# A change to a kernel

A Trainium2 kernel in Tile. Each change is traced through the code before it is run; then its result is given, and at the end why.

## The inputs

From the reference program:

~~~python
D_MODEL = 1024
BATCH = 1
SEQ = 512
DEPTH = 1
GRID_W = 64
CTX_LEN = 256
HEAD_DIM = 64
A_HEADS = 4
A_KV_HEADS = 2
A_WIDTH = A_HEADS * HEAD_DIM
A_KV_WIDTH = A_KV_HEADS * HEAD_DIM
HY_WIDTH = 256
HY_ORDER = 2
HY_IN = (HY_ORDER + 1) * HY_WIDTH
HY_BANDS = 16
HY_EMB_DIM = 1 + 2 * HY_BANDS
HY_HIDDEN = 64
HY_FILTER_CH = 2 * HY_ORDER * HY_WIDTH
HY_FAST_DECAY = 0.3
HY_SLOW_DECAY = 1.5
HY_TARGET = 1e-2
D_HEADS = 4
D_VALUE_DIM = 2 * HEAD_DIM
D_WIDTH = D_HEADS * D_VALUE_DIM
D_QK_WIDTH = D_HEADS * 2 * HEAD_DIM
MIX_WIDTH = A_WIDTH + HY_WIDTH + D_WIDTH
IN_SPLITS = (A_WIDTH, A_WIDTH + A_KV_WIDTH, A_WIDTH + 2 * A_KV_WIDTH, A_WIDTH + 2 * A_KV_WIDTH + HY_IN, A_WIDTH + 2 * A_KV_WIDTH + HY_IN + D_QK_WIDTH, A_WIDTH + 2 * A_KV_WIDTH + HY_IN + 2 * D_QK_WIDTH)
IN_WIDTH = A_WIDTH + 2 * A_KV_WIDTH + HY_IN + 2 * D_QK_WIDTH + D_WIDTH
D_FF = 2816
ROPE_THETA = 10000.0
Q_BLOCK = 128
EPS = 1e-6
kernel_name = 'hybrid_parallel_heads_flow_block'
~~~

The reference program's inputs, by name, type and shape:

~~~text
x: float32 [1, 512, 1024]
c: float32 [1, 1024]
ctx: float32 [1, 256, 1024]
c_ctx: float32 [1024]
norm1_g: float32 [1, 1024]
norm2_g: float32 [1, 1024]
w_mod: float32 [1, 1024, 6144]
b_mod: float32 [1, 6144]
w_in: float32 [1, 1024, 2816]
qn_a: float32 [1, 64]
kn_a: float32 [1, 64]
qn_d: float32 [1, 64]
kn_d: float32 [1, 64]
lam_q1: float32 [1, 64]
lam_k1: float32 [1, 64]
lam_q2: float32 [1, 64]
lam_k2: float32 [1, 64]
hy_conv_w: float32 [1, 3, 768]
hy_conv_b: float32 [1, 768]
hy_fw1: float32 [1, 33, 64]
hy_fb1: float32 [1, 64]
hy_fw2: float32 [1, 64, 64]
hy_fb2: float32 [1, 64]
hy_fw3: float32 [1, 64, 1024]
hy_fb3: float32 [1, 1024]
hy_freq: float32 [1, 64]
hy_bias: float32 [1, 2, 256]
g_out: float32 [1, 1024]
w_out: float32 [1, 1024, 1024]
w_up: float32 [1, 1024, 5632]
ffn_conv_w: float32 [1, 3, 2816]
ffn_conv_b: float32 [1, 2816]
w_down: float32 [1, 2816, 1024]
~~~

## The kernel

This version passes the check below. Parts that the changes do not touch are left out, as marked.

~~~python
import math
import numpy as np
import concourse.bass as bass
import concourse.tile as tile
from concourse import mybir
F32 = mybir.dt.float32
F32R = mybir.dt.float32r
AF = mybir.ActivationFunctionType
ALU = mybir.AluOpType
AX = mybir.AxisListType
PSUM = bass.MemoryType.PSUM
NOSYNC = mybir.DependencyInfo(mybir.DependencyClass.NoSync, mybir.DependencyReason.DATA)
P = 128
POOL_COMBINE = lambda tt: True
WO_LO = "ppppvvvv"
D_C, D_T, D_V = 1, 3, 5
LATE = 16
WO_AT = (24, 26, 28)
TAIL = (2, 0, 0, 0, 0, 0, 7, 0, 0, 2)
EVAC_A = lambda c, hh: True
D = 1024
T = 512
TC = 256
NK = D // P
FF = 2816
NFF = FF // P
EPS = 1e-6
LAM_INIT = 0.8 - 0.6 * math.exp(-0.3 * 0)
QK_SCALE = 64 ** -0.5
C_C, C_CC, C_N1, C_N2, C_HW, C_HB, C_GO, C_BM, C_FB1, C_FB2, C_FREQ, C_LAM, C_BS, NCOL = (
    0, 8, 16, 24, 32, 50, 56, 64, 96, 97, 98, 99, 103, 119)
def block_kernel(tc, x, ctxt, small, ffs, wmod1, wmod2, whyd, wqkvd, woutd, wupd, wdownd,
                 fw1d, fw2d, fw3d, hbiasd, gains, identd, zTd, decayd, dftd, coefd, roped, out, dbg=None):
    nc = tc.nc
    V, S, G, T_ = nc.vector, nc.scalar, nc.gpsimd, nc.tensor
    dma = nc.sync.dma_start
    def pool(name, bufs=1, side="left", space=None):
        kw = dict(name=name, bufs=bufs, reuse_waits="tile")
        if space is not None:
            kw["space"] = space
        else:
            kw["side"] = side
        cm = tc.tile_pool(**kw)
        p = cm.__enter__()
        p_close[id(p)] = cm
        return p
    p_close = {}
    def close(p):
        p_close.pop(id(p)).__exit__(None, None, None)
    def f(ap):
        return ap.bitcast(F32)
    def hi_of(dst, src, eng):
        if eng == "a":
            return S.copy(dst, src)
        elif eng == "v":
            V.tensor_copy(dst, src)
        else:
            G.tensor_scalar(dst, src, 1.0, 0.0, ALU.mult, ALU.add)
    def lo_of(dst, src, hi, eng):
        e = V if eng == "v" else G
        return e.tensor_tensor(dst, src, f(hi), ALU.subtract)
    def mm3(o, ah, al, bh, bl, start, stop):
        i0 = T_.matmul(o, ah, bh, start=start, stop=False)
        T_.matmul(o, ah, bl, start=False, stop=False)
        return i0, T_.matmul(o, al, bh, start=False, stop=stop)
    class Bank:
        def __init__(self, tile_):
            self.t, self.last = tile_, None
        def mm3(self, o, ah, al, bh, bl, stop):
            i0, i1 = mm3(o, ah, al, bh, bl, self.last is None, stop)
            if self.last is not None:
                tc.add_manual_dep(i0.ins, self.last.ins.name, NOSYNC, reason="order in the bank")
            self.last = i1
    cst = pool("cst")
    wp = pool("wp")
# ... lines 76 to 80 left out
    def pa(name):
        return psB.tile([P, 512], F32, tag="a", bufs=3, name=name)
    def pt(name):
        return psB.tile([P, 512], F32, tag="t", bufs=3, name=name)
    def pp(name):
        return psB.tile([P, 512], F32, tag="p", bufs=2, name=name)
    def big(name, shape=(P, 1024)):
        t = tmp.tile([P, 1024], F32, tag="b", bufs=4, name=name)
        return t
    class Stream:
        def __init__(self, pl, units, heng, leng, rb=3, hb=2, tag="w", rpl=None):
            self.pl, self.units, self.heng, self.leng = pl, units, heng, leng
            self.rb, self.hb, self.tag = rb, hb, tag
            self.rpl, self.rtag = (rpl, "wr") if rpl is not None else (pl, tag + "r")
            self.raw, self.split = {}, {}
        def load(self, i):
            if i < len(self.units) and i not in self.raw:
                r = self.rpl.tile([P, 1024], F32, tag=self.rtag, bufs=self.rb, name=f"{self.tag}r{i}")
                dma(r, self.units[i])
                self.raw[i] = r
        def prep(self, i):
            if i < len(self.units) and i not in self.split:
                self.load(i)
                r = self.raw[i]
                h = self.pl.tile([P, 1024], F32R, tag=self.tag + "h", bufs=self.hb, name=f"{self.tag}h{i}")
                l = self.pl.tile([P, 1024], F32R, tag=self.tag + "l", bufs=self.hb, name=f"{self.tag}l{i}")
                hi_of(h, r, self.heng(i))
                lo_of(l, r, h, self.leng(i))
                self.split[i] = (h, l)
        def get(self, i, ahead=None):
            a = self.hb if ahead is None else ahead
            for j in range(i, i + a):
                self.prep(j)
            for j in range(i + a, i + a + self.rb - 1):
                self.load(j)
            return self.split[i]
    fil = pool("fil", side="right")
    fil1 = pool("fil1", side="right")
    smA = fil1.tile([NCOL, P], F32, name="smA")
    dma(smA, small)
    ident = cst.tile([P, P], F32, name="ident")
    dma(ident, identd)
    zT = fil1.tile([33, T], F32, name="zT")
    dma(zT, zTd)
    fw1 = fil1.tile([33, 64], F32, name="fw1")
    dma(fw1, fw1d)
    rowt = [fil.tile([2, 512], F32, tag="rows", bufs=1, name=f"rows{n}") for n in range(3)]
    mraw = {}
    def mod1_load(*units):
        for i in units:
            mraw[i] = raw1.tile([P, 1024], F32, tag="r", bufs=7, name=f"mraw{i}")
            ins = dma(mraw[i], wmod1[i])
        return ins
    def mod1_spare(i, pl, nm, shape):
        r = pl.tile(shape, F32, tag=nm, bufs=1, name=f"mraw{i}")
        r2 = r.rearrange("p a c -> p (a c)")
        for j in range(r2.shape[1] // 1024):
            mraw[i + j] = r2[:, j * 1024:(j + 1) * 1024]
            dma(mraw[i + j], wmod1[i + j])
    mod1_load(4)
    fw2 = fil1.tile([P, 64], F32, name="fw2")
# ... lines 142 to 144 left out
    fw3 = fil1.tile([65, 1024], F32, name="fw3")
    dma(fw3, fw3d)
    mod1_load(6)
    decay = fil1.tile([P, 4, 256], F32, name="decay")
    dma(decay, decayd.rearrange("(a p) c -> p a c", p=P))
    hbias = fil.tile([1, 512], F32, name="hbias")
# ... lines 151 to 153 left out
    ones = cst.tile([P, P], F32, name="ones")
    V.memset(ones, 1.0)
    epsc = cst.tile([P, 1], F32, name="epsc")
    V.memset(epsc, EPS)
    mhalf = cst.tile([P, 64], F32, name="mhalf")
    V.memset(mhalf, -0.5)
    def rstd_of(o, ss, n, k):
        G.tensor_scalar(o, ss, 1.0 / n, EPS, ALU.mult, ALU.add)
        G.tensor_tensor(o, o, mhalf[:, :k], ALU.pow)
    cols = cst.tile([P, NCOL], F32, name="cols")
    t0 = pt("smAT")
    T_.transpose(t0[:, :NCOL], smA, ident[:NCOL, :NCOL])
    V.tensor_copy(cols, t0[:, :NCOL])
    sv = cst.tile([P, 16], F32, name="sv")
    S.activation(sv, cols[:, C_C:C_C + 16], AF.Silu)
    scol = cst.tile([P, 8, 2], F32, name="scol")
    for v in range(2):
        V.tensor_copy(scol[:, :, v], sv[:, 8 * v:8 * v + 8])
    TWO_PI = 2.0 * math.pi
# ... lines 173 to 175 left out
    MAGIC = 1.5 * 2.0 ** 23
    PI_LO = 3.1415925
    def ftmp(name):
        return fil.tile([P, 512], F32, tag="tmp", bufs=9, name=name)
    def sin_layer(dst, ps, bcol, name):
        ar, kk = ftmp(name + "a")[:, :256], ftmp(name + "k")[:, :256]
        V.tensor_scalar(ar, ps, cols[:, bcol:bcol + 1], cols[:, C_FREQ:C_FREQ + 1], ALU.add, ALU.mult)
        V.tensor_scalar(kk, ar, 1.0 / TWO_PI, MAGIC, ALU.mult, ALU.add)
        V.tensor_scalar(kk, kk, -MAGIC, None, ALU.add)
        for cw in (CW1, CW2, CW3):
            V.scalar_tensor_tensor(ar, kk, -cw, ar, ALU.mult, ALU.add)
        ins = V.tensor_scalar(ar, ar, PI_LO, -PI_LO, ALU.min, ALU.max)
        for o, i in dst:
            S.activation(o, ar[i], AF.Sin)
        return ins
    mps = pp("modc")
    def mod1_columns(n):
        for i in range(4):
            c = 8 + 8 * n + 2 * i
            T_.matmul(mps[:, c:c + 2], rowt[n][:, i * P:(i + 1) * P], ident[0:2, 0:2], start=True, stop=True)
    def mod1_steps():
        for n in range(3):
            t0 = pt(f"mod{n}")
            for k in range(8):
                w = mraw[4 + 4 * n + k // 2]
                T_.matmul(t0[0:2], scol[:, k], w[:, (k % 2) * 512:(k % 2 + 1) * 512], start=k == 0, stop=k == 7)
                if k == 1 and n:
                    mod1_columns(n - 1)
                if k == 7:
                    S.copy(rowt[n], t0[0:2])
                yield
    macc = [raw1.tile([P, 512], F32, name=f"mac{v}") for v in range(2)]
    def shift_step(u):
        for k in (2 * u, 2 * u + 1):
            r = mraw[u][:, (k % 2) * 512:(k % 2 + 1) * 512]
            for v in range(2):
                w = sv[:, 8 * v + k:8 * v + k + 1]
                if k == 0:
                    V.tensor_scalar(macc[v], r, w, None, ALU.mult)
                else:
                    ins = V.scalar_tensor_tensor(macc[v], r, w, macc[v], ALU.mult, ALU.add)
        return ins
    def shift_sums():
        for i in range(4):
            for v in range(2):
                T_.matmul(mps[:, 2 * i + v:2 * i + v + 1], macc[v][:, i * P:(i + 1) * P], ones[:, 0:1],
                          start=True, stop=True)
    mod1_run = mod1_steps()
    def mod1(n):
        for _ in range(n):
            next(mod1_run, None)
    dft = {}
    names = ("ce", "se", "co", "so", "ceT", "seT")
    def load_dft(g):
        pl, tg, bf = (raw1, "r", 7) if g < 2 else (wp, "wr", 3)
        stage = pl.tile([P, 1024], F32, tag=tg, bufs=bf, name=f"dft_{g}")
        st = stage.rearrange("p (m a f) -> p m a f", m=2, a=2)
        dma(st, dftd[2 * g:2 * g + 2].rearrange("m (a p) f -> p m a f", p=P))
        h = dfp.tile([P, 2, 2, 256], F32R, name=f"dfh{g}")
        l = dfp.tile([P, 2, 2, 256], F32R, name=f"dfl{g}")
        hi_of(h, st, "a")
        lo_of(l, st, h, "p")
        for j in range(2):
            dft[names[2 * g + j]] = (h[:, j], l[:, j])
    ss = cst.tile([P, 6], F32, name="ss1")
    sx = cst.tile([P, 2, 6], F32, name="sx1")
    rs = cst.tile([P, 6], F32, name="rs1")
    xn = {}
    def normalise(a):
        xo = big(f"xo{a}")
        dma(xo, x[a * P:(a + 1) * P, :] if a < 4 else ctxt[(a - 4) * P:(a - 3) * P, :])
        for j in range(2):
            junk = ftmp(f"xs{a}{j}") if a < 4 else hm_of(f"xs{a}{j}")
            S.activation(junk, xo[:, j * 512:(j + 1) * 512], AF.Square, accum_out=sx[:, j, a:a + 1])
        G.tensor_tensor(ss[:, a:a + 1], sx[:, 0, a:a + 1], sx[:, 1, a:a + 1], ALU.add)
        rstd_of(rs[:, a:a + 1], ss[:, a:a + 1], D, 1)
        G.tensor_scalar(xo, xo, rs[:, a:a + 1], 0.0, ALU.mult, ALU.add)
        xn[a] = xo
    A14 = dfp.tile([P, 5, 512], F32, name="A14")
    A2 = dfp.tile([P, 4, 512], F32, name="A2")
    coef = dfp.tile([P, 4, 6], F32, name="coef")
    rn = dfp.tile([P, 512], F32, name="rn")
    last = [None] * 6
    fold = {"s": {}, "d": {}}
    def fold_of(kind, i):
        src = sd[:, :, "sd".index(kind)]
        for nm, op, e in (("p", ALU.add, V), ("m", ALU.subtract, G if i else V)):
            o = ftmp(f"fp{kind}{nm}{i}")
            e.tensor_tensor(o, src[:, i], src[:, i + 2], op)
            h = fop.tile([P, 512], F32R, tag=f"fh{nm}{i}", bufs=1, name=f"fh{kind}{nm}{i}")
            l = fop.tile([P, 512], F32R, tag=f"fl{nm}{i}", bufs=1, name=f"fl{kind}{nm}{i}")
            last[0] = hi_of(h, o, "a")
            last[1] = lo_of(l, o, h, "v" if kind == "s" or nm == "p" else "p")
            fold[kind][nm, i] = (h, l)
    def transform(o, mat, m, src, parts=(1, 0)):
        mh, ml = dft[mat]
        for i in parts:
            h, l = src(i)
            mm3(o, mh[:, i, m * P:(m + 1) * P], ml[:, i, m * P:(m + 1) * P], h, l, i == 1, i == 0)
    spec = {}
    def spectrum(kind, mt, parts=(1, 0)):
# ... lines 277 to 292 left out
    def transposed(grp, dh, dl, v, hm_tile):
        n = len(grp) * P
        for k in range(NK):
            t0 = pt(f"xT{v}{k}")
            for j, a in enumerate(grp):
                T_.transpose(t0[:, j * P:(j + 1) * P], xn[a][:, k * P:(k + 1) * P], ident)
            hm = hm_tile(f"hm{v}{k}")
            if k % 2:
                last[2] = V.tensor_scalar(hm[:, :n], t0[:, :n], gs1[:, v, k:k + 1], modc[:, k, v:v + 1], ALU.mult, ALU.add)
            else:
                S.activation(hm[:, :n], t0[:, :n], AF.Identity, scale=gs1[:, v, k:k + 1], bias=modc[:, k, v:v + 1])
            last[3] = hi_of(dh[:, k], hm[:, :n], "a")
            last[4 + k % 2] = lo_of(dl[:, k], hm[:, :n], dh[:, k], "p" if k % 2 else "v")
            yield
    order = tc.manual_schedule(engines={mybir.EngineType.PE})
    order.__enter__()
    lower, upper = slice(0, 64), slice(64, P)
    t0 = pa("f1")
    for h_, sl in ((0, lower), (1, upper)):
        T_.matmul(t0[sl, :256], fw1, zT[:, h_ * 256:(h_ + 1) * 256], start=True, stop=True)
    h1 = fil1.tile([P, 256], F32, name="h1")
    sin_layer([(h1, slice(0, P))], t0[:, :256], C_FB1, "s1")
    mod1(2)
    h2 = fil1.tile([65, T], F32, name="h2")
    V.memset(h2[64:65], 1.0)
    t0 = pa("f2")
    for sl in (lower, upper):
        T_.matmul(t0[sl, :256], fw2[sl], h1[sl], start=True, stop=True)
    ins = sin_layer([(h2[0:64, :256], lower), (h2[0:64, 256:], upper)], t0[:, :256], C_FB2, "s2")
    mod1(4)
# ... lines 323 to 330 left out
    sd = fil.tile([P, 4, 2, 512], F32, name="sd")
    hf0 = fil.tile([P, 512], F32, name="hf0")
    l1 = pp("l1")
    hsum = {}
    def filter_part(a):
        hf, habs = [], []
        for d in range(2):
            t0 = pa(f"f3_{a}{d}")
            T_.matmul(t0, h2[:, a * P:(a + 1) * P], fw3[:, d * 512:(d + 1) * 512], start=True, stop=True)
            hf.append(hf0 if a == 0 and d == 0 else ftmp(f"hf{a}{d}"))
            V.tensor_tensor(hf[d].rearrange("p (o c) -> p o c", o=2), t0.rearrange("p (o c) -> p o c", o=2),
                            decay[:, a:a + 1, :].broadcast_to([P, 2, 256]), ALU.mult)
# ... lines 343 to 349 left out
    def filter_norm(n):
        T_.matmul(l1, ones, hsum[aorder[n]], start=n == 0, stop=n == 3)
    for n, a in enumerate(aorder):
        filter_part(a)
        if n < 3:
# ... lines 355 to 371 left out
    nrm = fil.tile([P, 512], F32, name="nrm")
    S.activation(nrm, l1, AF.Identity, bias=epsc)
    with tc.issue_after(last[0].ins):
        for a in (0, 1):
            normalise(a)
        mod1_load(12, 13)
        for a in (2, 3):
            normalise(a)
    loaded = mod1_load(14, 15)
    spectrum("s", 0, (1,))
# ... lines 382 to 398 left out
    modc = cst.tile([P, 16, 2], F32, name="modc")
    mv = mps[:, :32].rearrange("p (i v) -> p i v", v=2)
    V.tensor_tensor(modc, mv, cols[:, C_BS:C_BS + 16].unsqueeze(2).broadcast_to([P, 16, 2]), ALU.add)
    gs1 = cst.tile([P, 2, 8], F32, name="gs1")
# ... lines 403 to 406 left out
    hTh = hTp.tile([P, NK, T], F32R, name="hTh")
    hTl = hTp.tile([P, NK, T], F32R, name="hTl")
    hm_of = lambda name: tmp.tile([P, 512], F32, tag="hm", bufs=2, name=name)
    tr = transposed((0, 1, 2, 3), hTh, hTl, 0, ftmp)
    for n in range(NK):
        next(tr)
        if n in (1, 3, 5):
            spectrum("d", (n + 1) // 2)
    order.__exit__(None, None, None)
    hT_end = last[3], last[5]
    with tc.issue_after(last[2].ins):
# ... lines 418 to 421 left out
    cTh = cTp.tile([P, NK, TC], F32R, name="cTh")
    cTl = cTp.tile([P, NK, TC], F32R, name="cTl")
    hyp = pool("hyp", side="right")
    yhn = qk.tile([P, 4, 256], F32, tag="yhn", bufs=1, name="yhn")
    pmh = hyp.tile([P, 4, 256], F32R, tag="pmh", bufs=1, name="pmh1")
    pml = hyp.tile([P, 4, 256], F32R, tag="pml", bufs=1, name="pml1")
    xg = [hyp.tile([P, 4, 256], F32, name=f"xg{i}") for i in range(2)]
# ... lines 429 to 431 left out
    for u in range(6):
        wh, wl = shy.get(u)
        if u == 2:
            load_dft(2)
        wh, wl = (w.rearrange("p (k c) -> p k c", k=NK) for w in (wh, wl))
        part, ct = u // 2, u % 2
        o = pa(f"hy{u}")
        for k in range(NK):
            mm3(o, wh[:, k], wl[:, k], hTh[:, k], hTl[:, k], k == 0, k == NK - 1)
        ut = hyp.tile([P, T], F32, tag="ut", bufs=2, name=f"ut{u}")
# ... lines 442 to 445 left out
        fo = hyp.tile([P, T], F32, tag="fo", bufs=1, name=f"ufo{u}")
# ... lines 447 to 453 left out
        t0 = pt(f"hyT{u}")
# ... lines 455 to 469 left out
    def conv(order, pmh, pml):
        oc = slice(order * 256, (order + 1) * 256)
        PM = {"P": Bank(pp(f"P{order}")), "M": Bank(pp(f"M{order}"))}
        for mt in range(4):
# ... lines 474 to 480 left out
            t1 = hyp.tile([P, 2, 256], F32, tag="t1", bufs=2, name=f"t1{order}{mt}")
            t2 = hyp.tile([P, 2, 256], F32, tag="t2", bufs=2, name=f"t2{order}{mt}")
# ... lines 483 to 486 left out
            yh_ = hyp.tile([P, 2, 256], F32R, tag="yh", bufs=2, name=f"yh{order}{mt}")
            yl_ = hyp.tile([P, 2, 256], F32R, tag="yl", bufs=2, name=f"yl{order}{mt}")
# ... lines 489 to 496 left out
        ms = hyp.tile([P, 512], F32, tag="t1", bufs=2, name=f"ms{order}")
# ... lines 498 to 500 left out
        for a, op, e in ((0, ALU.add, V), (2, ALU.subtract, G)):
            t = hyp.tile([P, 512], F32, tag="t2", bufs=2, name=f"pm{order}{a}")
            V.tensor_tensor(t, PM["P"].t, ms, op)
# ... lines 504 to 506 left out
    pmh2 = hyp.tile([P, 4, 256], F32R, tag="pmh", bufs=1, name="pmh2")
    pml2 = hyp.tile([P, 4, 256], F32R, tag="pml", bufs=1, name="pml2")
    fl = lambda t, a: t[:, a:a + 2].rearrange("p a c -> p (a c)")
    for a, op in ((0, ALU.add), (2, ALU.subtract)):
        t = hyp.tile([P, 512], F32, tag="t2", bufs=2, name=f"zf{a}")
# ... lines 512 to 515 left out
    ssh = cst.tile([P, 4], F32, name="ssh")
    for a in range(4):
        t = hyp.tile([P, 512], F32, tag="t1", bufs=2, name=f"yhsq{a}")
        S.activation(t[:, :256], yhn[:, a], AF.Square, accum_out=ssh[:, a:a + 1])
    rsh = cst.tile([P, 4], F32, name="rsh")
# ... lines 521 to 528 left out
    qd = qk.tile([P, 4, 512], F32, tag="qd", bufs=1, name="qd")
    qa = qk.tile([P, 4, 256], F32, tag="qa", bufs=1, name="qa")
    kd = [vy.tile([P, 6, 256], F32, tag=f"kd{i}", bufs=1, name=f"kd{i}") for i in range(2)]
    ka = vy.tile([P, 6, P], F32, name="ka")
    gbc = tmp.tile([P, 4, 64], F32, name="gbc")
    for i in range(4):
        dma(gbc[:, i, :], gains[i:i + 1, :].broadcast_to([P, 64]))
    rope = tmp.tile([P, 2, 4, 64], F32, name="rope")
    dma(rope, roped.rearrange("s (a p) d -> p s a d", p=P))
    def tables(i):
        a = tmp.tile([P, 4, 64], F32, tag="cg", bufs=2, name=f"cg{i}")
        b = tmp.tile([P, 4, 64], F32, tag="sg", bufs=2, name=f"sg{i}")
        gb = gbc[:, i:i + 1, :].broadcast_to([P, 4, 64])
        with tc.issue_after(hT_end[1].ins):
            G.tensor_tensor(a, rope[:, 0], gb, ALU.mult)
            G.tensor_tensor(b, rope[:, 1], gb, ALU.mult)
        return a, b
    QADD = G
    def y_tile(name):
        return yp.tile([P, 2, T], F32R, tag="y", bufs=8, name=name)
    def rows_of(t, n):
        return t.rearrange("p a c -> p (a c)")[:, :n]
    def stack_q(name, tiles, ps, early, res):
        t0 = ps("qT" + name)
        for tt in range(4):
            T_.transpose(t0[:, tt * P:(tt + 1) * P], tiles(tt), ident)
        if early:
            qhl, qs = y_tile("qhl" + name), y_tile("qs" + name)
        else:
            qhl = att.tile([P, 2, T], F32R, tag="qhl", bufs=1, name="qhl" + name)
            qs = att.tile([P, 2, T], F32R, tag="qs", bufs=2, name="qs" + name)
        qh, ql = qhl[:, 0], qhl[:, 1]
        hi_of(qh, t0, "a")
        yield
        lo_of(ql, t0, qh, "v")
        dma(f(qs[0:64, 0]), f(qh[0:64]))
        dma(f(qs[64:P, 0]), f(ql[0:64]))
# ... lines 566 to 569 left out
    def stack_k(name, tiles, ps, early, res):
        if early:
            kh, kl, *ks = (rows_of(y_tile(f"{n}{name}"), 768) for n in ("kh", "kl", "ks0", "ks1"))
        else:
            kh = att.tile([P, 768], F32R, tag="kh", bufs=1, name="kh" + name)
            kl = att.tile([P, 768], F32R, tag="kl", bufs=2, name="kl" + name)
            ks = att.tile([P, 2, 768], F32R, tag="ks", bufs=2, name="ks" + name)
            ks = [ks[:, 0], ks[:, 1]]
        for half in range(2):
            t0 = ps(f"kT{half}" + name)
            for i in range(3):
                T_.transpose(t0[:, i * P:(i + 1) * P], tiles(3 * half + i), ident)
            sl = slice(half * 384, half * 384 + 384)
            hi_of(kh[:, sl], t0[:, :384], "a")
            yield
            lo_of(kl[:, sl], t0[:, :384], kh[:, sl], "v")
            if half:
                for j in range(2):
                    for half in range(2):
                        dma(f(ks[j][64 * half:64 * half + 64]), f(kh[64 * j:64 * j + 64]))
                res["k"] = ks, kl
            yield
    jobs = [("d", h) for h in range(4)] + [("a", b) for b in range(2)]
    prepared = [{} for _ in jobs]
    def prepare(i, ps, early=False):
        kind, h = jobs[i]
        if kind == "d":
            yield from stack_q(f"d{h}", lambda tt: qd[:, tt, h * P:(h + 1) * P], ps, early, prepared[i])
            yield from stack_k(f"d{h}", lambda kt: kd[h // 2][:, kt, (h % 2) * P:(h % 2 + 1) * P], ps, early, prepared[i])
        else:
            yield from stack_q(f"a{h}", lambda tt: qa[:, tt, h * P:(h + 1) * P], ps, early, prepared[i])
            if h == 0:
                yield from stack_k("a", lambda kt: ka[:, kt], ps, early, prepared[i])
            else:
                prepared[i]["k"] = prepared[i - 1]["k"]
    nlam = cst.tile([P, 1], F32, name="nlam")
    lp = cst.tile([P, 4], F32, name="lp")
    V.tensor_tensor(lp[:, 0:1], cols[:, C_LAM:C_LAM + 1], cols[:, C_LAM + 1:C_LAM + 2], ALU.mult)
    V.tensor_tensor(lp[:, 1:2], cols[:, C_LAM + 2:C_LAM + 3], cols[:, C_LAM + 3:C_LAM + 4], ALU.mult)
    t0 = pt("lamps")
    T_.matmul(t0[:, :2], ones, lp[:, 0:2], start=True, stop=True)
    V.tensor_copy(lp[:, 0:2], t0[:, :2])
    V.memset(lp[:, 2:4], math.e)
# ... lines 613 to 617 left out
    mcol = cst.tile([P, 4, 8], F32, name="mcol")
    m2s = {"n": 0, "pl": m2, "end": 3 * NK}
    def mod2_step():
        if "due" in m2s:
# ... lines 622 to 625 left out
        m2s["n"] = n + 1
        g, k = n // NK, n % NK
        r = m2s["pl"].tile([P, D], F32, tag="mr", bufs=2, name=f"mraw{g}{k}")
        dma(r, wmod2[g, k])
        if k == 0:
            m2s["a"] = m2s["pl"].tile([P, D], F32, tag="ma", bufs=1, name=f"macc{g}")
            V.tensor_scalar(m2s["a"], r, sv[:, 0:1], None, ALU.mult)
        else:
            V.scalar_tensor_tensor(m2s["a"], r, sv[:, k:k + 1], m2s["a"], ALU.mult, ALU.add)
        if k == NK - 1:
            def due(a=m2s["a"]):
                t0 = m2s["ps"](f"mc{g}")
                for i in range(NK):
                    T_.matmul(t0[:, 2 * i:2 * i + 2], a[:, i * P:(i + 1) * P], ones[:, 0:2], start=True, stop=True)
                V.tensor_tensor(mcol[:, g], t0[:, 0:16:2], cols[:, C_BM + 8 * g:C_BM + 8 * g + 8], ALU.add)
            m2s["due"] = due
    m2s["ps"] = pt
# ... lines 643 to 647 left out
    for ci, ch in enumerate(corder):
# ... lines 649 to 654 left out
        for u in range(2):
            for _ in range(MOD2[ci]):
                mod2_step()
            wh, wl = squ.get(2 * ci + u)
            wh, wl = (w.rearrange("p (k c) -> p k c", k=4) for w in (wh, wl))
            for b, bank in enumerate(banks):
                th, tl = (hTh, hTl) if b < 2 else (cTh, cTl)
                for j in range(2):
                    tt = (2 * b + j) if b < 2 else j
                    sl = slice(tt * P, (tt + 1) * P)
                    for kk in range(4):
                        k = 4 * u + kk
                        bank.mm3(bank.t[:, j * 256:(j + 1) * 256], th[:, k, sl], tl[:, k, sl], wh[:, kk], wl[:, kk],
                                 j == 1 and k == NK - 1)
        for b, bank in enumerate(banks):
            bank = bank.t
# ... lines 671 to 674 left out
            if ch in (0, 1, 2, 3, 4, 5):
# ... lines 676 to 679 left out
                src = bv[:, :, :ngr, :]
                if ti not in tabs:
                    tabs[ti] = tables(ti)
                t512 = lambda nm: big(f"{nm}{ch}{b}")[:, :2 * ngr * 64].rearrange("p (j g d) -> p j g d", j=2, g=ngr)
                sq = t512("sq")
                S.activation(sq, src, AF.Square)
                s8 = tmp.tile([P, 2, ngr], F32, tag="s8", bufs=2, name=f"s8{ch}{b}")
                V.tensor_reduce(s8, sq, AX.X, ALU.add)
                r8 = tmp.tile([P, 2, ngr], F32, tag="r8", bufs=2, name=f"r8{ch}{b}")
# ... lines 689 to 713 left out
            if ch == 5:
                if b == 0:
                    for i in range(2):
                        t = vy.tile([P, 6, P], F32, name=f"va{i}")
                        G.memset(t, 0.0)
                        Vt.append(t)
                for i in range(2):
                    cs = slice(128 + 64 * i, 192 + 64 * i)
                    S.copy(Vt[i][:, kt0:kt0 + 2, 64 * i:64 * i + 64], b2[:, :, cs])
            if ch >= 6:
                if b == 0:
                    Vt += [vy.tile([P, 6, P], F32, tag=f"vd{ch}{i}", bufs=1, name=f"vd{ch}{i}") for i in range(2)]
                for i in range(2):
                    t = Vt[2 + 2 * (ch - 6) + i]
                    cs = slice(i * P, (i + 1) * P)
                    hi_of(t[:, kt0:kt0 + 2, :], b2[:, :, cs], "v" if i else "a")
    while m2s["n"] < m2s["end"] or "due" in m2s:
        mod2_step()
    close(m2)
# ... lines 733 to 736 left out
    psC = pool("psC", space=PSUM)
    att = pool("att")
    def ps_y(name):
        return psC.tile([P, 512], F32, tag="y", bufs=1, name=name)
    def ps_t(name):
        return psC.tile([P, 512], F32, tag="t", bufs=3, name=name)
    def ps_s(name):
        return psC.tile([P, 1024], F32, tag="s", bufs=2, name=name)
    def scores(name, qs, ks, kl, j, tt):
        s = ps_s("s" + name)
        ql = qs[:, j, tt * P:(tt + 1) * P]
        hr = slice(64 * j, 64 * j + 64)
        for c0, c1 in ((0, 512), (512, 768)):
            T_.matmul(s[:, c0:c1], ql, ks[j][:, c0:c1], start=True, stop=False)
            T_.matmul(s[:, c0:c1], qs[hr, j, tt * P:(tt + 1) * P], kl[hr, c0:c1], start=False, stop=True)
        return s
    def exp_of(name, s, stat):
        mx = att.tile([P, 1], F32, tag="mx", bufs=4, name="mx" + name)
        V.tensor_reduce(mx, s[:, :768], AX.X, ALU.max, negate=True)
        p_ = att.tile([P, 768], F32, tag="p", bufs=8, name="p" + name)
        S.activation(p_, s[:, :768], AF.Exp, bias=mx, scale=1.0, accum_out=stat)
        return p_
    va_split = []
    def split_va():
        for j in range(2):
            t = vy.tile([P, 2, 6, P], F32R, tag=f"kd{j}", bufs=1, name=f"vas{j}")
            hi_of(t[:, 0], Vt[j], "a")
            yield
            lo_of(t[:, 1], Vt[j], t[:, 0], "p")
            va_split.append(t)
            yield
    def at_tiles(m, kind, name):
        at = att.tile([P, 6, 256], F32R if kind == "a" else F32, tag="at", bufs=3, name="at" + name)
        if kind == "d":
            return at, None
        return at, [vy.tile([P, 3, 256], F32R, tag=f"vd{6 + m % 2}{i}", bufs=1, name=f"al{i}{name}") for i in range(2)]
    def natural(name, ysb):
        t0 = ps_t("yn" + name)
        for tt in range(4):
            T_.transpose(t0[:, tt * P:(tt + 1) * P], ysb[:, tt * P:(tt + 1) * P], ident)
        return t0
    def y3(name):
        return att.tile([P, 512], F32, tag="y3", bufs=3, name=name)
    Y = [None] * 8
    def y_out(slot, name, yn, rev=False):
        t0 = ps_t("yT" + name)
        for tt in range(4):
            T_.transpose(t0[:, tt * P:(tt + 1) * P], yn(tt), ident)
        yt = y_tile(f"Y{slot}")
        gc = cols[:, C_GO + slot:C_GO + slot + 1]
        parts = ((slice(0, 256), yt[:, 0, :256], yt[:, 1, :256]),
                 (slice(256, 512), yt[:, 0, 256:][:, ::-1], yt[:, 1, 256:][:, ::-1])) if rev else \
            ((slice(0, 512), yt[:, 0], yt[:, 1]),)
        for sl, h, l in parts:
            S.activation(h, t0[:, sl], AF.Copy, scale=gc)
        yield
        for sl, h, l in parts:
            V.scalar_tensor_tensor(l, t0[:, sl], gc, f(h), ALU.mult, ALU.subtract)
        Y[slot] = yt
        yield
    def finish_d(h, yps, rr):
# ... lines 798 to 806 left out
        s4 = att.tile([P, 3, 4], F32, tag="s4", bufs=2, name=f"s4d{h}")
# ... lines 808 to 817 left out
    sta = att.tile([P, 4, 4], F32, name="sta")
    rra = att.tile([P, 4, 4], F32, name="rra")
    sa = att.tile([P, 3, 4], F32, name="sa")
    yna = {}
    def finish_a(b, yps):
# ... lines 823 to 828 left out
        yn = att.tile([P, 4, 2, 64], F32, name=f"yna{b}")
# ... lines 830 to 847 left out
    steps = []
    for i, (kind, h) in enumerate(jobs):
        if kind == "d":
            steps += [(i, kind, h, tt, None) for tt in range(4)]
# ... lines 852 to 854 left out
    def front(n, jj):
        i, kind, h, tt, j = steps[n]
        qs, (ks, kl) = prepared[i]["q"], prepared[i]["k"]
        nm = f"{kind}{h}{tt}{j}{jj}"
        if kind == "a":
            if jj:
                return lambda: []
            s = scores(nm, qs, ks, kl, j, tt)
            return lambda: [exp_of(nm, s, sta[:, tt, 2 * h + j:2 * h + j + 1])]
        if tt == 0 and jj == 0:
            state["st", i] = att.tile([P, 4, 2], F32, tag="st", bufs=2, name=f"std{h}")
            state["rr", i] = att.tile([P, 4, 2], F32, tag="rr", bufs=3, name=f"rrd{h}")
        st = state["st", i]
        s = scores(nm, qs, ks, kl, jj, tt)
        return lambda: [exp_of(nm, s, st[:, tt, jj:jj + 1])]
    def combine(n, pj):
        i, kind, h, tt, j = steps[n]
# ... lines 872 to 876 left out
        ml = att.tile([P, 1], F32, tag="ml", bufs=4, name=f"ml{nm}")
# ... lines 878 to 883 left out
    def transposes(n, p_, hh):
        i, kind, h, tt, j = steps[n]
        nm = f"{kind}{h}{tt}{j}{hh}"
        if tt % 2 == 0 and hh == 0:
            state["at", n // 2] = at_tiles(n // 2, kind, nm)
        at, al = state["at", n // 2]
        sl = slice((tt % 2) * P, (tt % 2 + 1) * P)
        t0 = ps_t("T" + nm)
        for i in range(3):
            T_.transpose(t0[:, i * P:(i + 1) * P], p_[:, (3 * hh + i) * P:(3 * hh + i + 1) * P], ident)
        tv = t0[:, :384].rearrange("p (i q) -> p i q", i=3)
        hi = at[:, 3 * hh:3 * hh + 3, sl]
        hi_of(hi, tv, "a")
        if al:
            later.append(lambda: lo_of(al[hh][:, :, sl], tv, hi, "v"))
    def values(n):
        i, kind, h, tt, j = steps[n]
        hf_ = tt // 2
        at, al = state["at", n // 2]
        if ("y", i) not in state:
            state["y", i] = ps_y(f"y{kind}{h}")
        yps = state["y", i]
        o = yps[:, hf_ * 256:(hf_ + 1) * 256]
        for kt in range(3 * (tt % 2), 3 * (tt % 2) + 3):
            if kind == "d":
                T_.matmul(o, Vt[2 + h][:, kt], at[:, kt], start=kt == 0, stop=kt == 5)
            else:
                v = va_split[j]
                state["last"] = mm3(o, v[:, 0, kt], v[:, 1, kt], at[:, kt], al[kt // 3][:, kt % 3],
                                    j == 0 and kt == 0, j == 1 and kt == 5)[1]
        if tt % 2 and hf_ == 1 and j != 0:
            start(finish_d(h, yps, state["rr", i]) if kind == "d" else finish_a(h, yps))
    running = []
    later = []
    waiting = {}
    def start(g):
        running.append(g)
    def advance():
        for g in list(running):
            try:
                next(g)
            except StopIteration:
                running.remove(g)
    wo = {}
    po = {}
    korder = (4, 5, 6, 7, 2, 3, 0, 1)
    def wo_unit(n_):
        r = wp.tile([P, D], F32, tag="wr", bufs=3, name=f"or{n_}")
        dma(r, woutd[n_])
        if n_ in (2, 7):
            pl, tg, bf = wx, "x", 1
        elif n_ in (3, 4):
            pl, tg, bf = dp, "o", 2
        else:
            pl, tg, bf = wp, "w", 2
        h = pl.tile([P, D], F32R, tag=tg + "h", bufs=bf, name=f"oh{n_}")
        l = pl.tile([P, D], F32R, tag=tg + "l", bufs=bf, name=f"ol{n_}")
        hi_of(h, r, "a")
        lo_of(l, r, h, WO_LO[n_])
        wo[n_] = h.rearrange("p (k c) -> p k c", k=2), l.rearrange("p (k c) -> p k c", k=2)
    def po_of(tt, n):
        return po[tt // 2, n][:, (tt % 2) * 512:(tt % 2 + 1) * 512]
    def accumulate(tt, n, i0, i1):
        if (tt // 2, n) not in po:
            po[tt // 2, n] = ps_s(f"o{tt}{n}")
        sl = slice(tt * P, (tt + 1) * P)
        for i in range(i0, i1):
            wh, wl = wo[4 * n + i // 2]
            y = Y[korder[i]]
            mm3(po_of(tt, n), y[:, 0, sl], y[:, 1, sl], wh[:, i % 2], wl[:, i % 2], i == 0, i == 7)
    held = {}
    n = 0
    on = lambda d: 0 <= n - d < len(steps)
    E_ = mybir.EngineType
    order = tc.manual_schedule(engines={E_.PE, E_.DVE, E_.Activation})
    order.__enter__()
    while n < len(steps) + D_V:
        if n in WO_AT:
            wo_unit(WO_AT.index(n))
        if n in (0, 4, 8, 12, 18):
            start(prepare((0, 4, 8, 12, 18).index(n) + 1, ps_t))
        if n == 13:
            start(split_va())
        if n in (6, 7):
            b = n - 6
            start(y_out(2 + b, f"h{b}", lambda tt, b=b: yhn[:, tt, b * P:(b + 1) * P], rev=True))
        late = n >= LATE
        if late:
            if on(D_T):
                for hh in range(2):
                    transposes(n - D_T, held[n - D_T][0], hh)
                held.pop(n - D_T)
            if n - 1 in waiting:
                held[n - 1] = waiting.pop(n - 1)()
            if on(D_C):
                combine(n - D_C, held[n - D_C])
            while later:
                later.pop(0)()
            advance()
# ... lines 983 to 1001 left out
    for cnt in TAIL:
        for tt, i in fill[:cnt]:
            accumulate(tt, 0, i, i + 1)
        del fill[:cnt]
        advance()
    while running:
        advance()
    for tt, i in fill:
        accumulate(tt, 0, i, i + 1)
    order.__exit__(None, None, None)
    gs2 = cst.tile([P, 8], F32, name="gs2")
    V.scalar_tensor_tensor(gs2, mcol[:, 2], 1.0, cols[:, C_N2:C_N2 + 8], ALU.add, ALU.mult)
    close(att)
    close(vy)
    x1p = pool("x1p")
    h2p = pool("h2p")
    up_ = pool("up")
    dp = pool("dp")
    x1 = x1p.tile([P, 4, D], F32, name="x1")
    h2h = h2p.tile([P, NK, T], F32R, name="h2h")
    h2l = h2p.tile([P, NK, T], F32R, name="h2l")
    for n_ in range(3, 8):
        wo_unit(n_)
    for tt in range(4):
        dma(x1[:, tt], x[tt * P:(tt + 1) * P, :])
    mrow = x1p.tile([P, D], F32, name="mrow")
    def spread(i, pst):
        for n in range(2):
            t0 = pst(f"mr{i}{n}")
            for k in range(4):
                src = mcol[:, 3 * i, 4 * n + k:4 * n + k + 1].broadcast_to([P, P])
                T_.transpose(t0[:, k * P:(k + 1) * P], src, ident)
            S.copy(mrow[:, n * 512:(n + 1) * 512], t0)
    spread(0, ps_t)
    ss2 = cst.tile([P, 3, 4], F32, name="ss2")
    rs2 = cst.tile([P, 4], F32, name="rs2")
    xn2 = {}
    def project(tt, n, i0=0):
        accumulate(tt, n, i0, 8)
        o, ns = po_of(tt, n), slice(n * 512, (n + 1) * 512)
        t = dp.tile([P, 512], F32, tag="ot", bufs=2, name=f"ot{tt}{n}")
        V.tensor_tensor(t, o, mrow[:, ns], ALU.mult)
        V.tensor_tensor(x1[:, tt, ns], x1[:, tt, ns], t, ALU.add)
        S.activation(t, x1[:, tt, ns], AF.Square, accum_out=ss2[:, n, tt:tt + 1])
        if n:
            V.tensor_tensor(ss2[:, 2, tt:tt + 1], ss2[:, 0, tt:tt + 1], ss2[:, 1, tt:tt + 1], ALU.add)
            rstd_of(rs2[:, tt:tt + 1], ss2[:, 2, tt:tt + 1], D, 1)
            xo = dp.tile([P, D], F32, tag="xo2", bufs=2, name=f"xo2{tt}")
            S.activation(xo[:, :512], x1[:, tt, :512], AF.Copy, scale=rs2[:, tt:tt + 1])
            V.tensor_scalar(xo[:, 512:], x1[:, tt, 512:], rs2[:, tt:tt + 1], None, ALU.mult)
            xn2[tt] = xo
    def modulate2(pair):
        hs = slice(pair * 256, pair * 256 + 256)
        for k in range(NK):
            t0 = ps_t(f"xT2{pair}{k}")[:, :256]
            for j in range(2):
                T_.transpose(t0[:, j * P:(j + 1) * P], xn2[2 * pair + j][:, k * P:(k + 1) * P], ident)
            hm = dp.tile([P, 256], F32, tag="hm2", bufs=2, name=f"hm2{pair}{k}")
            V.tensor_scalar(hm, t0, gs2[:, k:k + 1], mcol[:, 1, k:k + 1], ALU.mult, ALU.add)
            hi_of(h2h[:, k, hs], hm, "a")
            lo_of(h2l[:, k, hs], hm, h2h[:, k, hs], "v")
    HB = 4
    su = Stream(up_, [wupd[i] for i in range(2 * NFF)], lambda i: "a", lambda i: "p" if i < 4 else "v", rb=3, hb=HB, tag="u", rpl=wp)
    def pair_of(i):
        if i % 2:
            return ps_t(f"ua{i}"), ps_t(f"uv{i}")
        t = ps_s(f"u{i}")
        return t[:, :512], t[:, 512:]
    def up(i, w_, o, sl):
        wh, wl = (w.rearrange("p (k c) -> p k c", k=NK) for w in su.get(2 * i + w_, 3))
        for k in range(NK):
            mm3(o[:, sl], wh[:, k], wl[:, k], h2h[:, k, sl], h2l[:, k, sl], k == 0, k == NK - 1)
    for tt in range(4):
        project(tt, 0, 6)
    project(0, 1)
    project(1, 1)
    modulate2(0)
    project(2, 1)
    project(3, 1)
    halves = {}
    for i in range(2):
        halves[i] = pair_of(i)
        for w_ in range(2):
            up(i, w_, halves[i][w_], slice(0, 256))
    modulate2(1)
    close(dp)
    close(wx)
    close(yp)
    close(qk)
    ep = pool("ep")
    smB = ep.tile([88, P], F32, name="smB")
    dma(smB, ffs)
    fcol = ep.tile([P, 88], F32, name="fcol")
    gT = ep.tile([P, NFF, T], F32, name="gT")
    t0 = ps_y("smBT")
    T_.transpose(t0[:, :88], smB, ident[:88, :88])
    V.tensor_copy(fcol, t0[:, :88])
    m2s["pl"], m2s["ps"], m2s["end"] = ep, ps_y, 4 * NK
    for i in range(NFF):
        if 2 <= i < 20 and i % 2 == 0:
            mod2_step()
        if i == 20:
            spread(1, ps_y)
        oa, ov = halves[i] if i < 2 else pair_of(i)
        for w_, o in enumerate((oa, ov)):
            up(i, w_, o, slice(256, 512) if i < 2 else slice(0, 512))
        wc = lambda j: fcol[:, 22 * j + i:22 * j + i + 1]
        t = ep.tile([P, T], F32, tag="ga", bufs=2, name=f"ga{i}")
        S.activation(t, oa, AF.Identity, bias=wc(3), scale=wc(1))
        V.scalar_tensor_tensor(t[:, 1:], oa[:, :-1], wc(0), t[:, 1:], ALU.mult, ALU.add)
        V.scalar_tensor_tensor(t[:, :-1], oa[:, 1:], wc(2), t[:, :-1], ALU.mult, ALU.add)
        ge = ep.tile([P, T], F32, tag="ge", bufs=2, name=f"ge{i}")
        S.activation(ge, t, AF.Gelu_apprx_tanh)
        V.tensor_tensor(gT[:, i], ge, ov, ALU.mult)
    close(psC)
    psF = pool("psF", space=PSUM)
    acc = [psF.tile([P, 512], F32, name=f"dn{i}") for i in range(8)]
    sd = Stream(up_, [wdownd[i] for i in range(NFF)], lambda i: "a", lambda i: "v", rb=3, hb=HB, tag="u", rpl=wp)
    gs = {}
    def gsplit(k):
        if k not in gs:
            gh = ep.tile([P, T], F32R, tag="gh", bufs=HB, name=f"gh{k}")
            gl = ep.tile([P, T], F32R, tag="gl", bufs=HB, name=f"gl{k}")
            hi_of(gh, gT[:, k], "a")
            lo_of(gl, gT[:, k], gh, "v")
            gs[k] = (gh, gl)
        return gs[k]
    def down(k, tt, n):
        wh, wl = sd.get(k, 3 if k < NFF - 4 else 1)
        gh, gl = gsplit(k)
        sl = slice(tt * P, (tt + 1) * P)
        ns = slice(n * 512, (n + 1) * 512)
        mm3(acc[2 * tt + n], gh[:, sl], gl[:, sl], wh[:, ns], wl[:, ns], k == 0, k == NFF - 1)
    LAST = 4
    for k in range(NFF - LAST):
        for tt in range(4):
# ... lines 1138 to 1142 left out
    for tt in range(4):
        for n in range(2):
            for k in range(NFF - LAST, NFF):
                down(k, tt, n)
            ns = slice(n * 512, (n + 1) * 512)
            t = ep.tile([P, T], F32, tag="ga", bufs=2, name=f"fo{tt}{n}")
            V.tensor_tensor(t, acc[2 * tt + n], mrow[:, ns], ALU.mult)
# ... lines 1150 to 1194 left out
def _constants():
    f4 = np.float32
    n = 512
    order = np.concatenate([np.arange(256), np.arange(511, 255, -1)])
    pos = np.arange(n, dtype=f4)
    t = (pos / f4(n - 1))[:, None]
# ... lines 1201 to 1203 left out
    z = np.concatenate([t, np.cos(bw.astype(np.float64)), -np.sin(bw.astype(np.float64))], axis=-1).astype(f4)
    zT = z[order].T
    max_decay, min_decay = math.log(1e-2) / 0.3, math.log(1e-2) / 1.5
    deltas = np.linspace(min_decay, max_decay, 256, dtype=f4)
    decay = np.exp((-t * np.abs(deltas)).astype(np.float64)).astype(f4)[order]
    tt = (2 * np.arange(256) + 1)[:, None].astype(np.float64)
    j = np.arange(256)[None].astype(np.float64)
# ... lines 1211 to 1220 left out
    cl = np.tile(np.arange(64, dtype=f4), 8)
# ... lines 1222 to 1224 left out
    rope = np.stack([np.repeat(cs, 2, axis=1), np.stack([sn, -sn], axis=-1).reshape(512, 64)]).astype(f4)
    ident = np.eye(128, dtype=f4)
    return [np.ascontiguousarray(a.astype(f4)) for a in (ident, zT, decay, dft, coef, rope)]
def kernel(**inputs):
    import concourse.bacc as bacc
# ... lines 1230 to 1232 left out
    for n, a in enumerate(_lay_out(inputs)):
        arrays[f"in{n}_dram"] = a
        args.append(nc.dram_tensor(f"in{n}_dram", a.shape, F32, kind="ExternalInput").ap())
    o = nc.dram_tensor("out_dram", (T, D), F32, kind="ExternalOutput").ap()
# ... lines 1237 to 1241 left out
~~~

## The check

Each version is built for the chip and then run in the instruction-level simulator with its race detector on. The run must end, and the outputs must be finite and agree with the reference within bounds. A version can fail by a data race, a semaphore race, a deadlock, NaN or inf, wrong values, a read of memory that it has not written, or a refusal by the build. The simulator fills memory that was never written with NaN and refuses most reads of bytes that still belong to an earlier tile. Tile gives a tile its slot at its first write; tiles of one tag take their slots in the order in which the code first writes them, while other ready work may be reordered; a deadlock over slots is found when the kernel is built. The race detector takes semaphore waits and drains, with what follows from them, as order. Queue order serves between TensorE's matmuls and transposes, except in the row-tile case below; on another engine it does not order a compute instruction's write after an earlier compute instruction's read, whatever the distance. It also counts as data races, when nothing orders them, two engines on one PSUM bank and 32-partition quadrant, reads included; two matmuls from different row tiles of one tiling mode into one bank and quadrant; and two Pool instructions in which different Q7 cores both read or both write the same 16 partitions, the cores being counted from each operand's start partition. A wait on an engine's compute instruction covers its earlier compute instructions. Most reads of SBUF or PSUM bytes last written under another tensor's name are refused, padding included.

## Change 1, to the kernel above

~~~diff
--- before.py
+++ after.py
@@ -15,6 +15,7 @@
 WO_LO = "ppppvvvv"
 D_C, D_T, D_V = 1, 3, 5
 LATE = 16
+UP_AT, UP_AHEAD, UP_NEXT = 6, 3, 5
 WO_AT = (24, 26, 28)
 TAIL = (2, 0, 0, 0, 0, 0, 7, 0, 0, 2)
 EVAC_A = lambda c, hh: True
@@ -942,10 +943,14 @@
         lo_of(l, r, h, WO_LO[n_])
         wo[n_] = h.rearrange("p (k c) -> p k c", k=2), l.rearrange("p (k c) -> p k c", k=2)
     def po_of(tt, n):
-        return po[tt // 2, n][:, (tt % 2) * 512:(tt % 2 + 1) * 512]
+        if (tt, n) not in po:
+            if (tt, n) in ((0, 1), (1, 1)):
+                po[tt, n] = (ps_y, ps_t)[tt](f"o{tt}{n}")
+            else:
+                o = ps_s(f"o{tt}{n}")
+                po[tt, n], po[tt + 1, n] = o[:, :512], o[:, 512:]
+        return po[tt, n]
     def accumulate(tt, n, i0, i1):
-        if (tt // 2, n) not in po:
-            po[tt // 2, n] = ps_s(f"o{tt}{n}")
         sl = slice(tt * P, (tt + 1) * P)
         for i in range(i0, i1):
             wh, wl = wo[4 * n + i // 2]
@@ -1036,8 +1041,7 @@
     ss2 = cst.tile([P, 3, 4], F32, name="ss2")
     rs2 = cst.tile([P, 4], F32, name="rs2")
     xn2 = {}
-    def project(tt, n, i0=0):
-        accumulate(tt, n, i0, 8)
+    def project(tt, n):
         o, ns = po_of(tt, n), slice(n * 512, (n + 1) * 512)
         t = dp.tile([P, 512], F32, tag="ot", bufs=2, name=f"ot{tt}{n}")
         V.tensor_tensor(t, o, mrow[:, ns], ALU.mult)
@@ -1046,20 +1050,21 @@
         if n:
             V.tensor_tensor(ss2[:, 2, tt:tt + 1], ss2[:, 0, tt:tt + 1], ss2[:, 1, tt:tt + 1], ALU.add)
             rstd_of(rs2[:, tt:tt + 1], ss2[:, 2, tt:tt + 1], D, 1)
+    def normalise(pair):
+        for tt in (2 * pair, 2 * pair + 1):
             xo = dp.tile([P, D], F32, tag="xo2", bufs=2, name=f"xo2{tt}")
             S.activation(xo[:, :512], x1[:, tt, :512], AF.Copy, scale=rs2[:, tt:tt + 1])
             V.tensor_scalar(xo[:, 512:], x1[:, tt, 512:], rs2[:, tt:tt + 1], None, ALU.mult)
             xn2[tt] = xo
-    def modulate2(pair):
+    def modulate2(pair, k):
         hs = slice(pair * 256, pair * 256 + 256)
-        for k in range(NK):
-            t0 = ps_t(f"xT2{pair}{k}")[:, :256]
-            for j in range(2):
-                T_.transpose(t0[:, j * P:(j + 1) * P], xn2[2 * pair + j][:, k * P:(k + 1) * P], ident)
-            hm = dp.tile([P, 256], F32, tag="hm2", bufs=2, name=f"hm2{pair}{k}")
-            V.tensor_scalar(hm, t0, gs2[:, k:k + 1], mcol[:, 1, k:k + 1], ALU.mult, ALU.add)
-            hi_of(h2h[:, k, hs], hm, "a")
-            lo_of(h2l[:, k, hs], hm, h2h[:, k, hs], "v")
+        t0 = ps_t(f"xT2{pair}{k}")[:, :256]
+        for j in range(2):
+            T_.transpose(t0[:, j * P:(j + 1) * P], xn2[2 * pair + j][:, k * P:(k + 1) * P], ident)
+        hm = dp.tile([P, 256], F32, tag="hm2", bufs=2, name=f"hm2{pair}{k}")
+        V.tensor_scalar(hm, t0, gs2[:, k:k + 1], mcol[:, 1, k:k + 1], ALU.mult, ALU.add)
+        hi_of(h2h[:, k, hs], hm, "a")
+        lo_of(h2l[:, k, hs], hm, h2h[:, k, hs], "v")
     HB = 4
     su = Stream(up_, [wupd[i] for i in range(2 * NFF)], lambda i: "a", lambda i: "p" if i < 4 else "v", rb=3, hb=HB, tag="u", rpl=wp)
     def pair_of(i):
@@ -1067,23 +1072,45 @@
             return ps_t(f"ua{i}"), ps_t(f"uv{i}")
         t = ps_s(f"u{i}")
         return t[:, :512], t[:, 512:]
-    def up(i, w_, o, sl):
+    def up(i, w_, o, sl, ks=range(NK)):
         wh, wl = (w.rearrange("p (k c) -> p k c", k=NK) for w in su.get(2 * i + w_, 3))
+        for k in ks:
+            mm3(o[:, sl], wh[:, k], wl[:, k], h2h[:, k, sl], h2l[:, k, sl], k == 0, k == NK - 1)
+    order = tc.manual_schedule(engines={E_.PE})
+    order.__enter__()
+    for tt in range(4):
+        accumulate(tt, 0, 6, 8)
+        project(tt, 0)
+    for tt in range(3):
+        accumulate(tt, 1, 0, 8)
+        project(tt, 1)
+    halves = {0: pair_of(0)}
+    normalise(0)
+    k2 = 0
+    for i in range(8):
+        accumulate(3, 1, i, i + 1)
+        if i >= UP_AT:
+            modulate2(0, k2)
+            k2 += 1
+    project(3, 1)
+    halves[1] = ps_t("ua1"), ps_y("uv1")
+    for pair in range(2):
+        hs = slice(pair * 256, pair * 256 + 256)
+        k3 = 0
         for k in range(NK):
-            mm3(o[:, sl], wh[:, k], wl[:, k], h2h[:, k, sl], h2l[:, k, sl], k == 0, k == NK - 1)
-    for tt in range(4):
-        project(tt, 0, 6)
-    project(0, 1)
-    project(1, 1)
-    modulate2(0)
-    project(2, 1)
-    project(3, 1)
-    halves = {}
-    for i in range(2):
-        halves[i] = pair_of(i)
-        for w_ in range(2):
-            up(i, w_, halves[i][w_], slice(0, 256))
-    modulate2(1)
+            while k2 < min(k + UP_AHEAD, NK):
+                modulate2(pair, k2)
+                k2 += 1
+            for i in range(2):
+                for w_ in range(2):
+                    up(i, w_, halves[i][w_], hs, (k,))
+            if pair == 0 and k >= UP_NEXT:
+                if not k3:
+                    normalise(1)
+                modulate2(1, k3)
+                k3 += 1
+        k2 = k3
+    order.__exit__(None, None, None)
     close(dp)
     close(wx)
     close(yp)
@@ -1103,8 +1130,9 @@
         if i == 20:
             spread(1, ps_y)
         oa, ov = halves[i] if i < 2 else pair_of(i)
-        for w_, o in enumerate((oa, ov)):
-            up(i, w_, o, slice(256, 512) if i < 2 else slice(0, 512))
+        if i >= 2:
+            for w_, o in enumerate((oa, ov)):
+                up(i, w_, o, slice(0, T))
         wc = lambda j: fcol[:, 22 * j + i:22 * j + i + 1]
         t = ep.tile([P, T], F32, tag="ga", bufs=2, name=f"ga{i}")
         S.activation(t, oa, AF.Identity, bias=wc(3), scale=wc(1))
~~~

### Trace

1. Hunks in order.
   - Constants: adds `UP_AT, UP_AHEAD, UP_NEXT = 6, 3, 5`.
   - `po_of`/`accumulate`: output PSUM is now keyed `(tt, n)`. (0,1) is a `ps_y` tile (tag "y", bufs=1), (1,1) a `ps_t` tile (tag "t", bufs=3), and the others are halves of a `ps_s` tile (tag "s", bufs=2, two banks each).
   - `project`: loses its accumulation and its normalising half. `normalise(pair)` gets the latter (tag "xo2", bufs=2).
   - `modulate2`: handles one k per call (tags "t", "hm2").
   - `up` takes `ks`. The new block is under a PE manual schedule, with `halves[0]` in "s" and `halves[1] = ps_t("ua1"), ps_y("uv1")`, and both 256-column halves are done there.
   - FF loop: the up matmuls are skipped for i < 2.

2. Bank budget of psC: "y" 1, "t" 3, "s" 2 × 2 = 4, total 8. No pool grows, so space is not in question.

3. `po_of` indices. A first touch of (0,0) makes `po[0,0], po[1,0]`, and (2,0) makes `po[2,0], po[3,0]`. Could an odd tt come first? The `fill` list is set up in left-out lines (983 to 1001), so its order is not shown. With an ascending tt at each i the even one comes first. For n=1, (0,1) and (1,1) have their own tiles and (2,1) makes the pair for 2 and 3. Each (tt, n) is a separate bank, so a group's `start` clears no other group's bits. This closes for n=1 and stays open only on an unseen line for n=0.

4. Count of accumulations. The old `project(tt, 0, 6)` ran i=6,7 and the new block runs `accumulate(tt, 0, 6, 8)`. For n=1, tt 0..2 run 0..7 at once, and tt=3 runs one i per trip for i = 0..7, so `i == 0` starts and `i == 7` stops. At i=6 and 7, `modulate2(0, 0)` and `modulate2(0, 1)` write other banks. This closes.

5. Slots in "s", in PE order: o00, o20, o21, u0. o21 takes the slot of o00 after the VectorE reads in `project(0,0)` and `project(1,0)`. u0 takes the slot of o20 after `project(3,0)`. All of these are emitted before u0's first matmul and depend on nothing later. This closes.

6. Slots in "t": o11, xT2 0,0, xT2 0,1, xT2 0,2, ua1, xT2 0,3 and so on. ua1 is held until the FF loop, and the other two slots rotate, each freed by the `V.tensor_scalar(hm, t0, ...)` next to it. That read needs `gs2` and `mcol`, both set earlier. This closes.

7. modulate2 counters. Before pair 0, k2=2. At k=0 the `while` goes to 3, at k=3 to 6, at k=5 to 8. From k=5, `normalise(1)` runs once, since k3 is 0 only then, and `modulate2(1, 0..2)` run at k=5,6,7, so k3=3. In pair 1, k2=3: k=0 adds none, k=1 adds index 3, and k=5 reaches 8. Each `h2h[:, k, hs]` is written before its matmul. For "xo2", tile xo22 needs xo20 released. The last read of xo20 is `modulate2(0, 7)`, issued at k=5 before `normalise(1)`. This closes.

8. Up accumulation bits. Each of the four outputs is in its own bank. Pair 0 starts at k=0 over columns 0:256 and stops at k=7, and only then does pair 1 start over columns 256:512. The Trainium skill's PSUM page states that `first_mm` clears bits over the bank, not data, so the finished first half stays. Between matmuls of one engine writes land in issue order. This closes.

9. Weight stream with hb=4. `su.get(3, 3)` prepares units 3, 4, 5, and uh4, uh5 need the slots of uh0, uh1, which are read until pair 1, k=7. Could the PE order wait on uh4? The block reads only units 0..3. The ScalarE copy into uh4 waits, but ScalarE is not under this manual schedule, so the ready `hi_of(h2h...)` copies can go ahead. The raw loads ur6, ur7 wait behind it in "wr", and nothing in the block needs them. This closes.

10. Name reuse. The second `normalise` replaces the first in the same function, and the printed calls `normalise(a)` run before the redefinition. `order` is reassigned after its earlier exit. This closes.

11. Slot in "y", bufs=1. First-write order: the last attention yps, o01, uv1, then what follows. o01 is released by the VectorE and ScalarE work of `project(0, 1)`: `V.tensor_tensor(t, o, mrow[:, ns], ALU.mult)` is its only reader. uv1's first write is pair 0, k=0, i=1, w_=1. That is fine so far.

12. What takes "y" next? After `ep = pool("ep")` the unchanged lines are `t0 = ps_y("smBT")`, `T_.transpose(t0[:, :88], smB, ident[:88, :88])` and `V.tensor_copy(fcol, t0[:, :88])`. smBT needs the one "y" slot, so uv1 must be released. Who reads uv1 last? In the FF loop at i=1, `oa, ov = halves[i]` makes ov = uv1, and its read is `V.tensor_tensor(gT[:, i], ge, ov, ALU.mult)`.

13. Can that read run before smBT? `ge` comes from `S.activation(ge, t, AF.Gelu_apprx_tanh)`, and `t` from `S.activation(t, oa, AF.Identity, bias=wc(3), scale=wc(1))`. `wc = lambda j: fcol[:, 22 * j + i:...]` reads `fcol`, whose only writer is the copy out of smBT. The chain is: smBT waits for the release of uv1, which waits for gT[:, 1], which waits for ge, t, then fcol, then smBT. This is a cycle.

14. Could reordering escape it? Tiles of one tag are first written in code order, so smBT cannot take the slot before uv1, and uv1 is written earlier in the code and fixed in the PE order. No second "y" slot exists. Before the change `pair_of(1)` put both outputs of i=1 in "t", so "y" was free for smBT and no such cycle existed. The cycle holds on every schedule.

15. Rest of the FF loop. Skipping `up` for i < 2 is consistent, since both halves are already done, and `mod2_step` with `ps_y` begins at i=2, behind the cycle. `su.get(4, 3)` continues from unit 4. No other fault appears.

16. Weighing. The `fill` order for n=0 is an unseen point without evidence of fault. The single "y" slot held by uv1 across the smBT transpose is a certain circular wait, met while slots are assigned, before any data is computed. The forecast is a deadlock over slots, found when the kernel is built.

Verdict before the run: it deadlocks (chance of passing: 3 in 100).

### Result

The version deadlocked.

~~~text
DeadlockException: Deadlock detected!
Tile smBT_5012 (needed by I-5013, InstMatmult from kernel.py::1124) is waiting for a slot of tag 'y' of pool 'psC' (bufs=1); all of that tag's slots are held by uv1_4663.
Tile u4_5173 (needed by I-5180, InstMatmult from kernel.py::64) is waiting for a slot of tag 's' of pool 'psC' (bufs=2); all of that tag's slots are held by u0_4610, u2_5033.
Tile ua5_5241 (needed by I-5249, InstMatmult from kernel.py::64) is waiting for a slot of tag 't' of pool 'psC' (bufs=3); all of that tag's slots are held by ua1_4662, ua3_5101, uv3_5102.
Tile uh12_5243 (needed by I-5245, InstTensorCopy from kernel.py::55) is waiting for a slot of tag 'uh' of pool 'up' (bufs=4); all of that tag's slots are held by uh10_5174, uh11_5204, uh8_5103, uh9_5133.
Tile ur15_5277 (needed by I-5278, InstDMACopy from kernel.py::100) is waiting for a slot of tag 'wr' of pool 'wp' (bufs=3); all of that tag's slots are held by ur12_5178, ur13_5208, ur14_5247.
If the tiles on a line above must be live at the same time, raise bufs= for their tag or give some of them another tag.
  line 1265, in kernel: with tile.TileContext(nc, schedule_with_timeline_sim=True) as tc:
~~~

## Trying a fix

Step 13 found this circle: smBT_5012, first written by I-5013, waits for the one slot of tag 'y' in psC, held by uv1_4663. The message's other four lines stand behind it. smBT needs a slot whose release does not depend on fcol; tag 't' offers two.

~~~diff
--- before.py
+++ after.py
@@ -1121,5 +1121,5 @@
     fcol = ep.tile([P, 88], F32, name="fcol")
     gT = ep.tile([P, NFF, T], F32, name="gT")
-    t0 = ps_y("smBT")
+    t0 = ps_t("smBT")
     T_.transpose(t0[:, :88], smB, ident[:88, :88])
     V.tensor_copy(fcol, t0[:, :88])
~~~

In tag 't', ua1 holds one of 3 slots while smBT arrives; the other two last held xT2 tiles, freed by their VectorE reads. The copy into fcol frees smBT, then i=1 frees ua1 and uv1 before uv3 and the later 'y' tiles need them. No space is added. What remains is a second fault that the deadlock hid, such as a race in the interleaved block or a left-out fill order; neither seems likely. Chance of passing: 88 in 100.

The patched version passed the check.

The run confirms that smBT in tag "t" breaks the circle and shows no second fault; the patched version was not run on a chip. The patch cures the fault and keeps all of the change. The try's sentence that i=1 frees ua1 and uv1 before uv3 needs them is false as to uv3: ua3 and uv3 fit in the other two slots of "t" once smBT is released. Untested: `ps_t("uv1")` instead, leaving xT2 one slot.

## Why change 1 failed

The rule that decides is the check's: tiles of one tag are first written in code order, and the code gives "y" bufs=1. A tile whose only reader depends on the next tile of that tag therefore never gives up the slot.

Before the change `pair_of(1)` put both outputs of i=1 in "t", two of its three slots, so nothing that needed `fcol` held "y" when smBT came.

On a chip. The build stops while the instructions are being ordered, so no program exists and nothing reaches a chip.

The trace in hindsight. The forecast was right, by the true cause; step 13 decided it, following `wc` to `fcol` and back to smBT.

Step 9 is false where it says "The raw loads ur6, ur7 wait": "wr" has 3 slots, and by then ur0 to ur3 can be split and released, so ur4, ur5 and ur6 fit and only ur7 waits.

Step 11 is false where it says o01 is released by "the VectorE and ScalarE work": ScalarE squares `x1`, and the one reader is the VectorE multiply, as the same sentence ends.

Neither touches the verdict. Step 3 left the order of `fill` to unprinted lines; the patched version passed with that order as it is. The message names none of the block's other PSUM tiles as waiting, which agrees with steps 5 and 6.

To carry over. When a tile is moved to another tag and held past later code, find the later tile of that tag that needs its slot (with one slot, the next one) and check whether any reader of the held tile depends on it, also through bias or scale columns such as `fcol`.
